# A change to a kernel

A Trainium2 kernel in raw Bass. Each change is traced through the code before it is run; then its result is given, and at the end why.

## The inputs

From the reference program:

~~~python
D_MODEL = 1024
BATCH = 1
SEQ = 512
DEPTH = 2
DEC_BATCH = 8
DEC_SEQ = 8
PAST_LEN = 256
PAGE_SIZE = 128
D_ATTN = D_MODEL // 2
ATTN_HEAD_DIM = 64
N_ATTN_HEADS = D_ATTN // ATTN_HEAD_DIM
ATTN_SCALE = ATTN_HEAD_DIM ** -0.5
D_REC = D_MODEL - D_ATTN
REC_EXPAND = 128
N_REC_HEADS = D_REC // REC_EXPAND
REC_DV = D_REC // N_REC_HEADS
REC_CHUNK = 64
D_FF = 4 * D_MODEL
DILATED_PATTERNS = ((128, 1), (512, 4), (2048, 16))
MAX_WINDOW = max(w for w, _ in DILATED_PATTERNS)
BAND_BLOCK = 128
NUM_BUCKETS = 32
MAX_DISTANCE = MAX_WINDOW
RMS_EPS = 1e-6
NEG_INF = -1e30
MIN_FORGET = 1e-30
IN_COLS = 4 * D_REC + 3 * D_ATTN
kernel_name = "hymba_hgrn2_dilated_swa_decoder_step"
_drawn_inputs = setup_inputs
def setup_inputs(seed: int = 0) -> dict:
    key = jax.random.key(seed)
    ks = jax.random.split(key, 18)
    f32 = jnp.float32
    nrm = lambda k, shape, scale: scale * jax.random.normal(k, shape, f32)
    win = min(MAX_WINDOW, PAST_LEN)
    return {
        "x_prompt": nrm(ks[0], (BATCH, SEQ, D_MODEL), 1.0),
        "x_sample": nrm(ks[1], (DEC_BATCH, DEC_SEQ, D_MODEL), 1.0),
        "state_hgrn": nrm(ks[2], (DEPTH, DEC_BATCH, N_REC_HEADS, REC_EXPAND, REC_DV), 0.5),
        "cache_k": nrm(ks[3], (DEPTH, DEC_BATCH, win, N_ATTN_HEADS, ATTN_HEAD_DIM), 1.0),
        "cache_v": nrm(ks[4], (DEPTH, DEC_BATCH, win, N_ATTN_HEADS, ATTN_HEAD_DIM), 1.0),
        "rel_bias": nrm(ks[5], (NUM_BUCKETS, N_ATTN_HEADS), 0.5),
        "lb_raw": nrm(ks[6], (DEPTH, D_REC), 0.5),
        "w_in": nrm(ks[7], (DEPTH, D_MODEL, IN_COLS), D_MODEL ** -0.5),
        "w_out": nrm(ks[8], (DEPTH, D_MODEL, D_MODEL), D_MODEL ** -0.5),
        "w_up": nrm(ks[9], (DEPTH, D_MODEL, D_FF), D_MODEL ** -0.5),
        "w_down": nrm(ks[10], (DEPTH, D_FF, D_MODEL), D_FF ** -0.5),
        "g_mix_pre": 1.0 + nrm(ks[11], (DEPTH, D_MODEL), 0.02),
        "g_mix_post": 1.0 + nrm(ks[12], (DEPTH, D_MODEL), 0.02),
        "g_mlp_pre": 1.0 + nrm(ks[13], (DEPTH, D_MODEL), 0.02),
        "g_mlp_post": 1.0 + nrm(ks[14], (DEPTH, D_MODEL), 0.02),
        "g_rec_out": 1.0 + nrm(ks[15], (DEPTH, D_REC), 0.02),
        "g_attn_out": 1.0 + nrm(ks[16], (DEPTH, D_ATTN), 0.02),
    }
def setup_inputs(seed=0):
    import zlib
    import numpy as np
    out = dict(_drawn_inputs(seed))
    spreads = {}
    factors = {'g_mix_post': 3.021,
     'g_mlp_pre': 3.179,
     'g_mlp_post': 9.603,
     'g_rec_out': 18.788,
     'g_attn_out': 10.838}
    for name, (base, spread) in spreads.items():
        noise = np.random.default_rng([zlib.crc32(name.encode()), seed]).standard_normal(out[name].shape)
        drawn = base * np.exp(spread * noise) if base else spread * noise
        out[name] = __import__('jax').numpy.asarray(drawn.astype(out[name].dtype))
    for name, factor in factors.items():
        out[name] = (out[name] * factor).astype(out[name].dtype)
    return out
~~~

## The kernel

This version passes the check below. Parts that the changes do not touch are left out, as marked.

~~~python
from collections import namedtuple
from contextlib import ExitStack
import numpy as np
import concourse.bass as bass
from concourse import mybir
F32 = mybir.dt.float32
F32R = mybir.dt.float32r
U8 = mybir.dt.uint8
ALU = mybir.AluOpType
ACT = mybir.ActivationFunctionType
AX = mybir.AxisListType
P = 128
DEPTH, D, FF = 2, 1024, 4096
TP, NB, TB = 512, 8, 8
TS = NB * TB
TT = TP + TS
KC = D // P
HR, HA, DH = 4, 8, 64
HP = HA // 2
# ... lines 20 to 31 left out
RING = 4
WIDE = (320, 256)
# ... lines 34 to 36 left out
Out = namedtuple("Out", "n l ph i kind h k tile loads last ev evn")
KINDS = ("F", "Q", "G", "I", "V", "QA", "K")
ORDER = (("F", "Q", "G", "QA", "K", "V", "I"), ("F", "Q", "G", "I", "QA", "K", "V"))
GEMM_BANKS = 2
AHEAD = 5
JB = ((4, 5, 6, 7), (0, 1, 2, 3))
# ... lines 43 to 48 stand in the diff
POST_AT = (18, 19, 21, 22, 24, 25)
SPREAD_BANKS = ((5, 6), (2, 7))
Q_ORDER = ((0, 1, 2, 3), (2, 3, 0, 1))
JOINT = (2, 3)
MIX = (0, 4, 1, 5, 2, 6, 3, 7)
HC = KC // 2
# ... lines 55 to 61 left out
BLOCK_AT = {E_A11: (0, 0), E_A22: (1, HC), E_A12: (0, HC), E_S3: (1, 0)}
SUM_AT = {E_S1: (2, 0), E_S2: (2, HC), E_S4: (3, 0)}
def phases():
    i_units = []
    for h in range(2):
        units = []
        for kind in ORDER[h]:
            o = KINDS.index(kind)
            if kind in ("I", "V"):
                for pair in range(2):
                    units.append(((4 * o + 2 * pair, 4 * o + 2 * pair + 1),
# ... lines 73 to 75 left out
        i_units.append(units)
    def o_units(h):
        return [((28 + k,), [("O", h, k, None)]) for k in range(KC)]
    def m_units(kind, q, halves):
        first = 36 + 16 * q + (8 if kind == "D" else 0)
# ... lines 81 to 83 left out
        ks = MIX if kind == "U" and q in JOINT else range(KC)
# ... lines 85 to 87 left out
    for name, kind, q, halves in (("U0A", "U", 0, (0,)), ("D0A", "D", 0, (0,))):
        seq.append((name, m_units(kind, q, halves)))
    u1 = m_units("U", 1, (0,))
    seq += [("U1A", u1[:U1_CUT]), ("OB", o_units(1)), ("U1A", u1[U1_CUT:])]
    for name, kind, q, halves in (("D1A", "D", 1, (0,)), ("U2", "U", 2, (0, 1)), ("D2", "J", 2, (0, 1)),
                                  ("U3", "U", 3, (0, 1)), ("D3", "J", 3, (0, 1)),
                                  ("U0B", "U", 0, (1,)), ("D0B", "D", 0, (1,)), ("U1B", "U", 1, (1,)), ("D1B", "D", 1, (1,))):
        seq.append((name, m_units(kind, q, halves)))
    return seq
def schedule():
    outs, loads, numbered, pairs, count = [], [], 0, 0, {"a": 0, "d": 0}
    for l in range(DEPTH):
        at = {}
        for ph, units in phases():
            for blocks, made in units:
                mine = tuple(range(len(loads), len(loads) + len(blocks)))
                loads += [l * BLOCKS + b for b in blocks]
                for j, (kind, h, k, tile) in enumerate(made):
                    if kind == "J":
                        outs.append(Out(-1, l, ph, at.get(ph, 0), kind, h, k, tile, mine, mine, "j", pairs))
# ... lines 108 to 114 stand in the diff
                                    mine if j == len(made) - 1 else (), ev, count[ev]))
                    at[ph] = at.get(ph, 0) + 1
    return outs, loads
def steps_at():
    at = {}
    def put(ph, i, *step):
        at.setdefault((ph, i), []).append(step)
# ... lines 122 to 274 left out
def norm_no(l, k, h):
    if k == 0:
        return h if l == 0 else 2 + 8 * (l - 1) + 5 + 2 * h
    return 2 + 8 * l + {1: 0, 2: 1, 3: 4}[k] + (1 if k == 3 and l == DEPTH - 1 else 2) * h
# ... lines 279 to 282 left out
    return o.kind == "U" and o.tile in JOINT
# ... lines 284 to 287 left out
def bank_of(o):
    return FIRST_BANKS[o.n] if o.n < len(FIRST_BANKS) else o.n % GEMM_BANKS
# ... lines 290 to 294 left out
def constants():
# ... lines 296 to 312 left out
    masks.append(left_of(1))
# ... lines 314 to 323 left out
class Steps:
# ... lines 325 to 329 left out
    def wait(self):
        self.eng.wait_ge(self.sem, self.n)
def build(nc, xT, w, par, lbr, relb, s0, kcT, vc, cst_d, msk_d, rel_d, yT, sp_o, kT_o, v_o, ss_o, rel_row, rel_scr):
    ctx = ExitStack()
    at = [1152]
    def place(name, shape, dt=F32, offset=None):
        size = int(np.prod(shape[1:])) * (1 if dt == U8 else 4)
        if offset is None:
            offset = at[0]
            at[0] += (size + 31) // 32 * 32
        return nc.alloc_sbuf_tensor_at(name, list(shape), dt, offset=offset)
    x = place("x", [P, KC, TT])
    raw = place("w_raw", [P, RING, KC, P])
    whi = place("w_high", [P, RING, KC, P], F32R)
    wlo = place("w_rest", [P, RING, KC, P], F32R)
    o_hh, o_hl, o_reg, o_key, o_vt, o_va = [], [], [], [], [], []
# ... lines 346 to 353 stand in the diff
            tiles.append(place(f"{name}{h}", shape, dt))
            if tiles is vt and h:
                at[0] += 4 * HP * TB
    o_f = at[0]
    at[0] += 4096
# ... lines 359 to 362 left out
    o_states = at[0]
# ... lines 364 to 378 left out
    prm = place("prm", [P, DEPTH, N_PAR])
    lb = place("lb", [P, DEPTH, HR])
    lbc = place("lbc", [P, 2, HR])
    lbi = place("lb_inv", [P, DEPTH, HR])
# ... lines 383 to 387 left out
    assert at[0] <= 229344, at[0]
# ... lines 389 to 396 left out
    def part(h, first):
        return o_reg[h] + 4 * WIDE[h] * first
    fz = [reg[h][:, 0:4, :] for h in range(2)]
    qq = [reg[h][:, 4:8, :] for h in range(2)]
    qa = [reg[h][:, 8:12, :] for h in range(2)]
    gg = [reg[h][:, 12:16, :] for h in range(2)]
    kb = [reg[h][:, 16:20, :] for h in range(2)]
# ... lines 404 to 414 stand in the diff
    t4_h = place("t4_high", [P, HC, n_a], F32R, offset=o_key[0] + 10240)
    t4_l = place("t4_rest", [P, HC, n_a], F32R, offset=o_key[1])
    t4_raw = place("t4_raw", [P, HC, n_a], offset=o_key[1])
    t2_hz = place("t2_high", [P, TS + HC * n_b], F32R, offset=o_key[1] + 5120)
    t2_l = place("t2_rest", [P, HC, n_b], F32R, offset=o_key[1] + 9472)
    t2_raw = place("t2_raw", [P, HC, n_b], offset=o_key[1] + 9472)
    ub = [place(f"u_b{e}", [P, 2, n_b], offset=o) for e, o in enumerate((o_key[0] + 15360, o_key[1] + 13568))]
    ua = place("u_a", [P, 2, 2, n_a], offset=o_states)
    s_tile = place("w_sums", [P, 3, HC, P], offset=o_states)
    t_parts = ((t4_h, t4_l, t4_raw, mix_a), (uh[1], ul[1], t1_raw, mix_b), (None, t2_l, t2_raw, mix_b), (t3_h, t3_l, t3_raw, mix_a))
    def t_high(i, c):
        return t2_hz[:, TS + n_b * c:TS + n_b * (c + 1)] if i == T2 else t_parts[i][0][:, c, t_parts[i][3]]
# ... lines 427 to 434 left out
    def entry_source(p, i):
        if i in SUM_AT and p % HC:
            return s_tile[:, sorted(SUM_AT).index(i)]
        slot, c = SUM_AT[i] if i in SUM_AT else BLOCK_AT[i]
        slot += 0 if i in SUM_AT else 2 * (p % 2)
        return raw[:, slot, c:c + HC, :]
    o_raw, o_sq, ao = fz, qq, qa
    kt = [place("k_tok0", [P, HR, 2, P], offset=part(1, 20)), place("k_tok1", [P, HR, 2, P], offset=part(0, 16))]
    a_sq = [place(f"att_sq{h}", [P, HP, WIDE[h]], offset=o_vt[h]) for h in range(2)]
    s_in = [place(f"s_in{a}", [P, NB, P], offset=o)
            for a, o in enumerate((o_f, o_hh[0], part(1, 12), part(1, 20)))]
    v_exp = place("v_exp", [P, NB, P], offset=o_hl[0])
    qx = [[place(f"q_mov{h}{g}", [P, 2, 3, WIDE[h] // 2], offset=part(1 - h, 20 - 4 * g)) for g in range(2)] for h in range(2)]
    kc = [place(f"kc{s}", [P, HP, PAST + TB], offset=o) for s, o in enumerate((part(0, 16), o_vt[1]))]
# ... lines 449 to 456 stand in the diff
    last_t = place("last_scaled", [P, KC, WIDE[1]], offset=part(0, 16))
    first_h = place("first_high", [P, KC, WIDE[0]], F32R, offset=part(0, 8))
    first_l = place("first_rest", [P, KC, WIDE[0]], F32R, offset=part(1, 0))
    first_x = place("first_x", [P, KC, WIDE[0]], offset=part(1, 10))
    rel_sb = place("rel_sb", [P, NREL], offset=o_key[1])
    rel_r = place("rel_r", [P, NREL], offset=o_vt[1])
    rel_l = place("rel_l", [P, HA], offset=o_vt[1] + 4 * NREL)
# ... lines 464 to 470 stand in the diff
             "qb", "s_done", "s_max", "p_exp", "p_t", "pt_there", "pv_done", "ao_there",
             "b_in00", "b_in01", "b_in10", "b_in11", "kc_in0", "kc_in1", "vc_in00", "vc_in01", "vc_in10", "vc_in11",
             "ss_done", "ss_max", "sp_exp", "sp_norm", "sp_t", "spt_there", "spv_done", "mo_set", "sel_done", "so_there",
             "a_sq", "a_den", "a_ms", "a_root", "a_inv", "a_spr", "a_scaled", "a_hi", "a_lo",
             "sq", "ssq", "n_ms", "n_root", "n_inv", "nap", "x_two", "h_hi", "h_even", "h_odd",
             "u_sq", "u_set", "j_sum", "j_hi", "j_lo", "j_done", "j_ev", "t_raw", "t_hi", "t_lo", "x_hi", "x_lo", "f_mul", "w_lo_0", "w_lo_1", "dv", "st_out", "k_out", "v_out", "y_out", "gained", "last_d", "w_hi_0"]
    S = {n: ctx.enter_context(nc.semaphore(n)) for n in names}
# ... lines 478 to 488 left out
    last_pair = {(o.l, o.k): o for o in outs if o.kind == "J" and o.tile == Q_ORDER[0][-1]}
    u_no, sq_no, split_u = {}, {}, []
    for o in outs:
        if o.kind == "U":
            u_no[o.l, o.h, o.k, o.tile] = len(u_no) + 1
            if not unsplit(o):
                sq_no[o.l, o.h, o.k, o.tile] = len(sq_no) + 1
                split_u.append(u_no[o.l, o.h, o.k, o.tile])
    made = {(o.l, o.kind, o.h, o.k, o.tile): o for o in outs}
    def evicted(l, kind, h, k, tile=None):
        o = made[l, kind, h, k, tile]
        return S["ev_" + o.ev], o.evn
# ... lines 501 to 510 left out
    def level_of(h, lv, g):
# ... lines 512 to 515 left out
        src = tot(h, lv - 1)
# ... lines 517 to 534 left out
    with nc.Block() as block:
        @block.sync
        def _(sp):
# ... lines 538 to 638 left out
            def k_store(l, h):
                sem, value = evicted(l, "K", h, HP - 1)
                sp.wait_ge(sem, value)
                c = slice(FIRST[h], FIRST[h] + WIDE[h])
                sp.dma_start(kT_o[l:l + 1, :, :, c].rearrange("o p j t -> p (o j) t"), key[h][:]).then_inc(S["k_out"], 16)
            def v_store(l, h):
                sem, value = evicted(l, "V", h, 1, len(TILES[h]) - 1)
# ... lines 646 to 675 left out
        def _(pool):
# ... lines 677 to 687 left out
            def lev(l, h, G, g):
                k = 2 * l + h
                for lv in ((1, 2), (3, 4), (5, 6), (7,))[G]:
                    if lv == 1:
                        if h and g == 0:
                            pool.wait_ge(S["s_out0"], 32 * l + 32)
                        pool.wait_ge(S["f_set"], 4 * k + 2 * g + 2)
# ... lines 695 to 717 left out
            def kc_own(l, p):
                if p:
                    pool.wait_ge(S["ss_done"], HP * l + p)
                else:
                    pool.wait_ge(S["k_t"], 4 * l + 2)
                    pool.wait_ge(*evicted(l, "K", 0, HP - 1))
                for s in range(2):
                    c = TB * (2 * p + s)
                    V.tensor_copy(kc[s][:, :, PAST:PAST + TB], key[0][:, :, c:c + TB]).then_inc(S["k_own"], 1)
# ... lines 727 to 743 left out
        def _(act):
            A = nc.scalar
            def high(v):
                act.wait_ge(S[f"w_in{v % RING}"], 16 * (v // RING + 1))
                A.activation(whi[:, v % RING], raw[:, v % RING], ACT.Copy).then_inc(S["w_hi"], 1)
            def half_high(p, i):
# ... lines 750 to 755 left out
                A.activation(half_block(whi, e), entry_source(p, i), ACT.Copy).then_inc(S["j_hi"], 1)
            def mix_high(l, q, c, which):
                n = HC * (len(JOINT) * l + JOINT.index(q)) + c
                for i in which:
                    act.wait_ge(S["t_raw"], 4 * n + T_SET[i])
                    A.activation(t_high(i, c), t_whole(i, c), ACT.Copy).then_inc(S["t_hi"], 1)
            def square(m, c, src, n):
                if c > 1:
                    act.wait_ge(S["ssq"], 7 * m + max(1, c - 2))
                elif m:
                    act.wait_ge(S["ssq"], 7 * m - 1 + c)
                A.activation(sqs[:, c % 2, 0:n], src, ACT.Square).then_inc(S["sq"], 1)
# ... lines 768 to 790 left out
            def pre(l, k, h, p):
# ... lines 792 to 797 left out
                for c in (2 * p, 2 * p + 1):
                    if (k, h) == (2, 0):
                        act.wait_ge(S["x_two"], 4 * (4 * l + h) + p + 1)
                        A.activation(hh[h][:, c, :], x[:, c, FIRST[h]:FIRST[h] + WIDE[h]], ACT.Copy, scale=gain[:, c:c + 1])\
                            .then_inc(S["h_hi"], 1)
                    else:
                        act.wait_ge(S["nap"], scaled_before(m) + c + 1)
                        A.activation(hh[h][:, c, :], (acc[h] if m else first_x)[:, c, :], ACT.Copy).then_inc(S["h_hi"], 1)
            uses = [(S["ev_a"], outs[0].evn), (S["ev_a"], outs[1].evn)]
            gates = [0]
            ups = [0]
            def evict(o):
                n = WIDE[o.h]
                src = ps[:, bank_of(o), 0:n]
                if o.kind == "U" and o.h == 0:
                    return
                act.wait_ge(S["blk"], o.n + 1)
                if o.kind == "F":
                    if o.n < N_FIRST:
                        act.wait_ge(S["f_mul"], o.n + 1)
                        src = tmp[:, o.n, 0:n]
                    A.activation(kb[o.h][:, o.k, :], src, ACT.Sigmoid, scale=-1.0)
                    A.activation(fz[o.h][:, o.k, :], src, ACT.Sigmoid).then_inc(S["ev_a"], 1)
                elif o.kind in ("Q", "G"):
# ... lines 822 to 824 left out
                    A.activation(tmp[:, s, 0:n], src, ACT.Sigmoid).then_inc(S["gate"], 1)
                    gates[0] += 1
                    uses[s] = (S["ev_d"], o.evn)
                elif o.kind == "U":
# ... lines 829 to 831 left out
                    A.activation(tmp[:, s, 0:n], src, ACT.Relu).then_inc(S["ev_a"], 1)
                elif o.kind in ("I", "V"):
                    if o.l and o.kind == "V" and o.k == 0 and o.tile == 0:
                        act.wait_ge(S["v_out"], 48 * o.l)
                    rows = TILES[o.h][o.tile][1]
# ... lines 837 to 851 stand in the diff
                    s = (gates[0] + ups[0]) % 2
                    ups[0] += 1
                    if unsplit(o):
                        uses[s] = (S["u_set"], u_no[o.l, 1, o.k, o.tile])
                        return
                    k = sq_no[o.l, o.h, o.k, o.tile] - 1
                    uses[s] = (S["u_sq"], k + 1)
                    act.wait_ge(S["ev_a" if o.h else "ev_d"], o.evn)
# ... lines 860 to 867 left out
                            act.wait_ge(S["k_out"], 32 * (o.l + 1))
                            act.wait_ge(S["v_out"], 48 * (o.l + 1))
                        A.activation(whole_u(o), tmp[:, s, 0:n], ACT.Square)
                    else:
                        A.activation(tmp[:, 2 + k % 2, 0:n], tmp[:, s, 0:n], ACT.Square)
# ... lines 873 to 882 stand in the diff
                free_for_queries(act, l, h, g)
                act.wait_ge(*evicted(l, "Q", h, 2 * g + 1))
                A.activation(qx[h][g][:, :, 0:2, :], qq[h][:, heads[g], :].rearrange("p a (t two) -> p a two t", two=2), ACT.Copy)\
                    .then_inc(S[f"qx_a{g}"], 1)
            def q_keep(l, h, G, g):
# ... lines 888 to 891 left out
                A.activation(moving(h, g, 0, cols, s), right(qq[h][:, heads[g], cols], s), ACT.Copy).then_inc(S[f"qx_a{g}"], 1)
            def q_low(l, h, G, g):
# ... lines 894 to 896 left out
                A.activation(moving(h, g, 1, cols, s), right(qq[h][:, heads[g], cols], s), ACT.Copy).then_inc(S[f"qx_a{g}"], 1)
            def k_t(l, h):
                for g in range(2):
                    act.wait_ge(S["k_t"], 4 * l + 2 * h + g + 1)
                    A.activation(kt[h][:, heads[g]], ps[:, 3 + g, :].rearrange("p (a c n) -> p a c n", a=2, c=2), ACT.Copy)\
                        .then_inc(S["k_there"], 1)
                    if g == 1 and h == 0:
                        A.activation(kts[:], ps[:, 2, 0:2 * P], ACT.Copy).then_inc(S["k_there"], 1)
            def v_t(l):
                act.wait_ge(S["v_t"], l + 1)
                A.activation(vt[0][TS:P, 2, 0:2 * P], ps[TS:P, 6, 0:2 * P], ACT.Copy).then_inc(S["v_there"], 1)
            def out(l, h):
                for g in range(2):
                    act.wait_ge(S["o_done"], 4 * l + 2 * h + g + 1)
                    src = ps[:, 3 + g, :].rearrange("p (a t) -> p a t", a=2)
                    A.activation(o_raw[h][:, heads[g], pro(h)], src, ACT.Copy)
                    A.activation(o_sq[h][:, heads[g], pro(h)], src, ACT.Square).then_inc(S["o_there"], 1)
            def s_rd(l, e):
                act.wait_ge(S["s_rd"], HR * l + e + 1)
                A.activation(s_tok[:], ps[:, 2, 256:512], ACT.Copy).then_inc(S["tok_there"], 1)
            def s_o(l, e):
                if e == HR - 1:
                    act.wait_ge(S["s_o"], HR * l + HR)
                    src = ps[:, 2, 0:256].rearrange("p (a t) -> p a t", a=HR)
                    A.activation(o_raw[0][:, :, 0:TS], src, ACT.Copy)
                    A.activation(o_sq[0][:, :, 0:TS], src, ACT.Square).then_inc(S["o_there"], 1)
# ... lines 923 to 928 left out
            def r_spr(l, h, g):
# ... lines 930 to 936 left out
                A.activation(hh[h][:, heads[g], :], o_sq[h][:, heads[g], :], ACT.Copy).then_inc(S["r_hi"], 1)
# ... lines 938 to 946 left out
            def pt_(l, h, u):
                n, k = unit(l, h, u), (2 * h + u % 2 + 1) * P
                act.wait_ge(S["p_t"], n + 1)
                if h == 0:
                    src = ps[:, 7, 0:2 * k].rearrange("p (s n) -> p s n", s=2)
                else:
                    src = ps[:, 3:5, 0:k]
                A.activation(pt[h][:, :, 0:k], src, ACT.Copy).then_inc(S["pt_there"], 1)
            def pv(l, h, u):
                n = unit(l, h, u)
                act.wait_ge(S["pv_done"], n + 1)
                src = ps[:, 2 if h == 0 else 7, 0:P]
                A.activation(ao[h][:, u // 2, pro(h, u % 2)], src, ACT.Copy).then_inc(S["ao_there"], 1)
# ... lines 960 to 963 left out
            def s_pt(l, p):
                act.wait_ge(S["sp_t"], HP * l + p + 1)
                A.activation(pts[:, 0:2 * P], ps[:, 6, 0:256], ACT.Copy)
                A.activation(pts[0:TS, 2 * P:3 * P], ps[0:TS, 6, 256:384], ACT.Copy).then_inc(S["spt_there"], 1)
# ... lines 968 to 982 left out
            def a_spr(l, h, g):
                k = 4 * l + 2 * h + g
                act.wait_ge(S["a_scaled"], 2 * k + 2)
                A.activation(hh[h][:, HR + 2 * g:HR + 2 * g + 2, :], a_sq[h][:, heads[g], :], ACT.Copy).then_inc(S["a_hi"], 1)
            def x_high(c):
# ... lines 988 to 990 left out
                A.activation(first_h[:, c, :], x[:, c, 0:WIDE[0]], ACT.Copy, scale=gain[:, c:c + 1]).then_inc(S["x_hi"], 1)
# ... lines 992 to 1022 left out
            def pair_squares(o):
                for k in (2 * o.k, 2 * o.k + 1):
                    act.wait_ge(S["j_ev"], EVICTS * o.evn + (EV_X2 if k % 2 == 0 else EV_Y_A))
                    square(norm_no(o.l, 3, 0), k, acc[0][:, k, :], WIDE[0])
# ... lines 1027 to 1042 left out
            for o in outs:
                if o.kind == "J":
                    pair(o)
                    steps(o, table)
                    continue
                if o.kind != "D":
# ... lines 1049 to 1051 left out
                if o.kind == "U":
# ... lines 1053 to 1055 left out
                for v in o.last:
                    if N_SOON <= v < n_loads - RING:
                        act.wait_ge(S["blk"], o.n + 1)
                        if v + RING in pair_of and v % RING == RING - 1:
                            continue
                        if v + RING in pair_of:
                            for e in (2 * (v % RING), 2 * (v % RING) + 1):
# ... lines 1063 to 1069 stand in the diff
        def _(pe):
            held = {}
            def take(*keys):
                for k in keys:
                    if k in held:
                        pe.wait_ge(*held[k])
            def gemm(o):
                h, n, bank = o.h, WIDE[o.h], bank_of(o)
                for v in o.loads:
                    name, value = lo_of[v]
                    if v:
                        pe.wait_ge(S[name], value)
                take(bank)
                hi, lo = (first_h, first_l) if o.n < N_FIRST else (uh[h], ul[h]) if o.kind == "D" else (hh[h], hl[h])
                slot = o.loads[0] % RING
# ... lines 1085 to 1090 stand in the diff
                            t0, rows = TILES[h][o.tile]
                            last = pe.matmul(ps[0:rows, bank, 0:256].rearrange("p (s n) -> p s n", s=2),
                                             xt[:, c, t0:t0 + rows], wt[:, slot:slot + 2, c, :], **flags)
                        else:
                            last = pe.matmul(ps[:, bank, 0:n], wt[:, slot, c, :], xt[:, c, :], **flags)
                last.then_inc(S["blk"], 1)
                held[bank] = (S["ev_" + o.ev], o.evn)
            def normed(o, c):
# ... lines 1099 to 1102 left out
                k = 2 if o.kind == "U" else 0
# ... lines 1104 to 1112 left out
            def pair(o):
# ... lines 1114 to 1116 left out
                work = ((bx, slice(0, n_a), lambda c: (uh[0][:, c, :], ul[0][:, c, :])),
                        (bz, slice(0, n_a), lambda c: (t4_h[:, c, :], t4_l[:, c, :])),
                        (bx, slice(0, n_a), lambda c: (uh[0][:, HC + c, :], ul[0][:, HC + c, :])),
                        (bv, slice(0, n_b), lambda c: (uh[1][:, c, :], ul[1][:, c, :])),
                        (by_, mix_a, lambda c: (t_high(T2, c), t2_l[:, c, :])),
                        (bv, slice(0, n_b), lambda c: (uh[1][:, HC + c, :], ul[1][:, HC + c, :])),
                        (by_, slice(0, n_a), lambda c: (t3_h[:, c, :], t3_l[:, c, :])))
                for i, (bank, cols, moving_of) in enumerate(work):
# ... lines 1125 to 1171 left out
            def lev(l, h, G, g):
                k = 2 * l + h
                if G == 0:
                    if l == 0:
                        pe.wait_ge(S["c_in"], 64)
                    pe.wait_ge(S["f_set"], 4 * k + 2 * g + 2)
# ... lines 1178 to 1284 left out
            def s_upd(l, q):
                i, half = q // 2, q % 2
# ... lines 1287 to 1324 left out
            def pt_(l, h, u):
# ... lines 1326 to 1328 left out
                for s in range(2):
                    for j in range(i + 1):
                        dst = ps[:, 7, (s * (i + 1) + j) * P:(s * (i + 1) + j + 1) * P] if h == 0 else \
# ... lines 1332 to 1336 left out
            def pv(l, h, u):
# ... lines 1338 to 1342 left out
                bank, c0 = (2 if h == 0 else 7), 0
# ... lines 1344 to 1390 left out
            def s_sel(l, p):
# ... lines 1392 to 1394 left out
                for s in range(2):
                    dst = ps[:, 7, 0:TS].rearrange("p (j s t) -> p j s t", j=HP, s=2)[:, :, s, :]
# ... lines 1397 to 1438 left out
        def _(dve):
            V = nc.vector
            own = Steps(dve, S["dv"])
# ... lines 1442 to 1445 left out
            def sums(p, which):
                for n in which:
                    s1, s2, s4, s3 = (entry_source(p, e) for e in (E_S1, E_S2, E_S4, E_S3))
                    a11, a12, a22 = (entry_source(p, e) for e in (E_A11, E_A12, E_A22))
                    if n == 0:
# ... lines 1451 to 1460 left out
                        V.tensor_tensor(s1, s3, a22, ALU.add).then_inc(S["j_sum"], 1)
                    elif n == 1:
                        dve.wait_ge(S["j_sum"], 4 * p + 1)
                        V.tensor_tensor(s2, s1, a11, ALU.add).then_inc(S["j_sum"], 1)
                    elif n == 2:
                        dve.wait_ge(S["j_sum"], 4 * p + 2)
                        V.tensor_tensor(s4, s2, a12, ALU.add).then_inc(S["j_sum"], 1)
                    else:
                        dve.wait_ge(S["j_sum"], 4 * p + 1)
                        V.tensor_tensor(s3, s3, a11, ALU.add).then_inc(S["j_sum"], 1)
# ... lines 1471 to 1481 left out
            def mix(o):
# ... lines 1483 to 1494 left out
                V.tensor_tensor(t_whole(T2, c), four, t_whole(T1, c), ALU.add).then_inc(S["t_raw"], 1)
# ... lines 1496 to 1504 left out
            def pair(o):
# ... lines 1506 to 1510 left out
                if o.k == 0:
                    if opens:
                        dve.wait_ge(S["ev_d"], made[o.l, "D", 0, KC - 1, JOINT[0] - 1].evn)
                    else:
                        dve.wait_ge(S["j_ev"], EVICTS * p)
                for i in range(PRODUCTS):
# ... lines 1517 to 1519 left out
                    if i == 0:
# ... lines 1521 to 1527 left out
                        else:
                            V.tensor_tensor(b1, b1, prompt, ALU.add).then_inc(S["j_ev"], 1)
# ... lines 1530 to 1535 left out
                    elif i == 1:
                        dve.wait_ge(S["j_ev"], done + 1)
                        V.tensor_tensor(a2, a2, ps[:, bz, 0:n_a], ALU.add).then_inc(S["j_ev"], 1)
                    elif i == 2:
                        V.tensor_tensor(a1, a1, ps[:, bx, 0:n_a], ALU.add).then_inc(S["j_ev"], 1)
                    elif i == 3:
                        dve.wait_ge(S["j_ev"], done + EV_X)
                        V.tensor_tensor(b2, b2, ps[:, bv, 0:n_b], ALU.subtract).then_inc(S["j_ev"], 1)
# ... lines 1544 to 1546 left out
                    elif i == 5:
                        dve.wait_ge(S["j_ev"], done + EV_Y)
                        V.tensor_tensor(b1, b1, ps[:, bv, 0:n_b], ALU.add).then_inc(S["j_ev"], 1)
                    elif i == 6:
                        dve.wait_ge(S["j_ev"], done + EV_V)
                        V.tensor_tensor(a2, a2, ps[:, by_, 0:n_a], ALU.add).then_inc(S["j_ev"], 1)
                        V.tensor_tensor(b2, b2, ps[:, by_, mix_a], ALU.add).then_inc(S["j_ev"], 1)
                    at = i - (3 if o.k == 0 else 1)
# ... lines 1555 to 1582 left out
            def post(l, k, h, p):
# ... lines 1584 to 1594 left out
                for c in (2 * p, 2 * p + 1):
                    V.scalar_tensor_tensor(acc[h][:, c, :], acc[h][:, c, :], gain[:, c:c + 1], every[:, 0:n],
# ... lines 1597 to 1599 left out
                V.tensor_tensor(x[:, two, cols], x[:, two, cols], acc[h][:, two, :], ALU.add).then_inc(S["x_two"], 1)
            def last(l, p):
                two, cols = slice(2 * p, 2 * p + 2), slice(FIRST[1], TT)
                if p == 0:
                    dve.wait_ge(S["n_inv"], norm_no(l, 3, 1) + 1)
# ... lines 1605 to 1608 left out
                V.tensor_tensor(x[:, two, cols], x[:, two, cols], last_t[:, two, :], ALU.add).then_inc(S["last_d"], 1)
            def pre(l, k, h, p):
                m, n = norm_no(l, k, h), WIDE[h]
                gain = prm[:, l, KC * k:KC * k + KC]
                cols = slice(FIRST[h], FIRST[h] + n)
                to = acc[h] if m else first_x
# ... lines 1615 to 1620 left out
                if p:
                    for c in (2 * p - 2, 2 * p - 1):
                        dve.wait_ge(S["h_hi"], 8 * (4 * l + k + h) + c + 1)
                        done = S["h_odd" if c % 2 else "h_even"]
                        if (k, h) == (2, 0):
                            V.scalar_tensor_tensor(hl[h][:, c, :], x[:, c, cols], gain[:, c:c + 1], hh[h][:, c, :].bitcast(F32),
                                                   ALU.mult, ALU.subtract).then_inc(done, 1)
                        else:
                            V.tensor_tensor(hl[h][:, c, :], to[:, c, :], hh[h][:, c, :].bitcast(F32), ALU.subtract)\
                                .then_inc(done, 1)
            def f_scaled(o):
                dve.wait_ge(S["blk"], o.n + 1)
# ... lines 1633 to 1641 stand in the diff
                        dve.wait_ge(S["s_out0"], 32 * o.l + 32)
                    dve.wait_ge(S["gate"], n_gate[0])
                    dst = (qq if o.kind == "Q" else gg)[o.h][:, o.k, :]
                    V.tensor_tensor(dst, src, tmp[:, gate_slot[o.n], 0:n], ALU.mult).then_inc(S["ev_d"], 1)
                elif o.kind == "U" and o.h == 0:
                    if o.k == 0 and o.tile == 0:
                        dve.wait_ge(S["n_inv"], norm_no(o.l, 2, o.h) + 1)
                    if slot_user[o.n]:
                        dve.wait_ge(*slot_user[o.n])
# ... lines 1651 to 1656 stand in the diff
                    at_q = Q_ORDER[o.h].index(o.tile)
                    if at_q and o.k == 0 and Q_ORDER[o.h][at_q - 1] in JOINT:
# ... lines 1659 to 1665 stand in the diff
            def after(o):
                n = WIDE[o.h]
                if o.kind == "F":
                    dve.wait_ge(S["ev_a"], o.evn)
                    if o.l == 0 and o.h == 0 and o.k == 0:
# ... lines 1671 to 1673 left out
                    own(V.tensor_scalar(f, f, one, lb[:, o.l, o.k:o.k + 1], ALU.mult, ALU.add))
                    V.tensor_scalar(k, k, one, None, ALU.mult)
                    own.wait()
                    V.tensor_scalar(f, f, MIN_FORGET, None, ALU.max).then_inc(S["f_set"], 1)
                elif o.kind == "U":
                    if unsplit(o):
# ... lines 1680 to 1682 left out
                        dve.wait_ge(S["ev_a"], o.evn)
# ... lines 1684 to 1697 left out
                    V.tensor_tensor(ul[o.h][:, o.k, :], whole, uh[o.h][:, o.k, :].bitcast(F32),
                                    ALU.subtract).then_inc(S["u_set"], 1)
                elif o.kind == "O" or (o.kind == "D" and o.tile == Q_ORDER[o.h][-1]):
                    m = norm_no(o.l, 1 if o.kind == "O" else 3, o.h)
# ... lines 1702 to 1712 left out
            def lower():
                dve.wait_ge(S["lb_exp"], 1)
                own(V.tensor_tensor(lbc[:, 0, :], lb[:, 0, :], lb[:, 1, :], ALU.add))
                own.wait()
                own(V.reciprocal(lbc[:, 1, :], lbc[:, 0, :]))
                own.wait()
                own(V.tensor_tensor(lb[:], lb[:], lbc[:, 1:2, :].broadcast_to([P, DEPTH, HR]), ALU.mult))
                own.wait()
                own(V.tensor_tensor(lbc[:, 0, :], lb[:, 0, :], lb[:, 1, :], ALU.add))
                own.wait()
                own(V.tensor_tensor(lb[:, 1, :], lbc[:, 0, :], lb[:, 0, :], ALU.subtract))
                own.wait()
                own(V.memset(lb[:, 0, :], 0.0))
                own.wait()
                own(V.tensor_scalar(lbi[:], lb[:], -1.0, 1.0, ALU.mult, ALU.add))
                own.wait()
# ... lines 1729 to 1732 left out
            def q_odd(l, h, G, g):
                free_for_queries(dve, l, h, g)
                dve.wait_ge(*evicted(l, "Q", h, 2 * g + 1))
                dve.wait_ge(S["f_set"], 4 * (2 * l + h) + 2 * g + 2)
# ... lines 1737 to 1752 left out
            def lev(l, h, G, g):
# ... lines 1754 to 1791 left out
                if G == 0:
# ... lines 1793 to 1807 left out
                    own.wait()
# ... lines 1809 to 1815 left out
                own.wait()
                own(fill(1, 3 * G - 1, 2 * s))
                own.wait()
                fill(2, 3 * G, 2 * s).then_inc(S[f"sc_set{g}"], 1)
            def upd(l, h):
                for a in range(HR):
# ... lines 1822 to 1826 left out
                    for c in range(2):
                        t = 2 * h + c
                        src = ps[:, 3 + g, o0 + c * P:o0 + c * P + P]
                        if t == 0:
                            ins = V.tensor_copy(states[:, a, 0, :], src)
                        else:
                            if c:
                                own.wait()
# ... lines 1835 to 1842 left out
            def s_upd(l, q):
                i, half = q // 2, q % 2
# ... lines 1845 to 1849 left out
                for m, a in enumerate((i, i + 2)):
# ... lines 1851 to 1853 left out
                    V.tensor_tensor(s, s, ps[:, 3 + m, :].rearrange("p (b v) -> p b v", b=4), ALU.add).then_inc(S["s_new"], 1)
# ... lines 1855 to 1871 left out
            def q_big(l, p):
# ... lines 1873 to 1875 left out
                dve.wait_ge(*evicted(l, "QA", 0, HP - 1))
                if n < 2:
                    dve.wait_ge(S["one_set"], 5)
                for e in range(2):
                    r = slice(DH * e, DH * e + DH)
                    for s in range(2):
                        dst = qbig[r, p % 2, s, :, 16 * s + TB * e:16 * s + TB * e + TB]
# ... lines 1883 to 1899 left out
            def s_sc(l, p):
# ... lines 1901 to 1904 left out
                V.tensor_tensor(ps_s[:, 0:PAST], ps[:, 5, 0:PAST], ts_cache[:], ALU.add).then_inc(S["ss_max"], 1)
# ... lines 1906 to 1913 left out
            def s_div(l, p):
# ... lines 1915 to 1917 left out
                own.wait()
# ... lines 1919 to 1960 left out
            V.tensor_tensor(wlo[:, 1], raw[:, 1], whi[:, 1].bitcast(F32), ALU.subtract).then_inc(S["w_lo_1"], 1)
# ... lines 1962 to 1966 left out
            V.tensor_tensor(lb[:], lb[:], lbc[:, 0:1, :].broadcast_to([P, DEPTH, HR]), ALU.subtract).then_inc(S["lb_set"], 1)
# ... lines 1968 to 2062 left out
~~~

## The check

Each version is built for the chip and then run in the instruction-level simulator with its race detector on. The run must end, and the outputs must be finite and agree with the reference within bounds. A version can fail by a data race, a semaphore race, a deadlock, NaN or inf, wrong values, a read of memory that it has not written, or a refusal by the build. The simulator fills memory that was never written with NaN and refuses most reads of bytes that still belong to an earlier tile.

## Change 1, to the kernel above

~~~diff
--- before.py
+++ after.py
@@ -43,6 +43,7 @@
 FIRST_BANKS = (0, 1, 3, 4, 2, 7)
 N_FIRST = 4
 N_SOON = 3
+PAIRED = ("QA", "K", "O", "D")
 EVICT = {"F": "a", "Q": "d", "I": "a", "V": "a", "QA": "a", "K": "a", "G": "d", "O": "a", "U": "d", "D": "d"}
 IB_CUT = 18
 U1_CUT = 2
@@ -108,7 +109,7 @@
                         pairs += 1
                         at[ph] = at.get(ph, 0) + 1
                         continue
-                    ev = "a" if kind == "U" and h else EVICT[kind]
+                    ev = "a" if kind == "U" and h else "d" if kind in PAIRED and h else EVICT[kind]
                     count[ev] += 1
                     numbered += 1
                     outs.append(Out(numbered - 1, l, ph, at.get(ph, 0), kind, h, k, tile, mine,
@@ -346,8 +347,13 @@
     hh, hl, reg, key, vt, va = [], [], [], [], [], []
     for h in range(2):
         n = WIDE[h]
-        for tiles, starts, name, shape, dt in ((hh, o_hh, "h_high", [P, KC, n], F32R), (hl, o_hl, "h_rest", [P, KC, n], F32R),
-                                               (reg, o_reg, "reg", [P, 24, n], F32), (key, o_key, "key", [P, HP, n], F32),
+        if h:
+            o_pair = at[0]
+            h_pair = place("h_pair", [P, KC, 2, n], F32R)
+            hh.append(h_pair[:, :, 0, :])
+            hl.append(h_pair[:, :, 1, :])
+        split = () if h else ((hh, o_hh, "h_high", [P, KC, n], F32R), (hl, o_hl, "h_rest", [P, KC, n], F32R))
+        for tiles, starts, name, shape, dt in (*split, (reg, o_reg, "reg", [P, 24, n], F32), (key, o_key, "key", [P, HP, n], F32),
                                                (vt, o_vt, "v_tok", [P, 3 - h, 512], F32),
                                                (va, o_va, "va_tok", [P, 3 - h, 512], F32)):
             starts.append(at[0])
@@ -404,11 +410,12 @@
     sc = [place(f"sc{h}", [P, HR, 256], offset=part(h, 20)) for h in range(2)]
     scs = place("scs", [P, HR // 2, TS], offset=part(0, 20) + 4096)
     acc = [reg[h][:, 0:8, :] for h in range(2)]
-    uh = [place(f"u_high{h}", [P, KC, WIDE[h]], F32R, offset=part(h, 8)) for h in range(2)]
-    ul = [place(f"u_rest{h}", [P, KC, WIDE[h]], F32R, offset=part(h, 16)) for h in range(2)]
+    u_pair = place("u_pair", [P, KC, 2, WIDE[1]], F32R, offset=part(1, 8))
+    uh = [place("u_high", [P, KC, WIDE[0]], F32R, offset=part(0, 8)), u_pair[:, :, 0, :]]
+    ul = [place("u_rest", [P, KC, WIDE[0]], F32R, offset=part(0, 16)), u_pair[:, :, 1, :]]
     n_a, n_b = WIDE
     mix_a, mix_b = slice(TS, n_a), slice(0, n_b)
-    t1_raw = place("t1_raw", [P, HC, n_b], offset=part(1, 16))
+    t1_raw = place("t1_raw", [P, HC, 2, n_b], offset=part(1, 8))[:, :, 1, :]
     t3_h = place("t3_high", [P, HC, n_a], F32R, offset=o_key[0])
     t3_l = place("t3_rest", [P, HC, n_a], F32R, offset=o_key[0] + 5120)
     t3_raw = place("t3_raw", [P, HC, n_a], offset=o_key[0] + 5120)
@@ -449,8 +456,8 @@
     vcs = [[place(f"vc{i}{s}", [P, 2, 512], offset=o) for s, o in enumerate(two)]
            for i, two in enumerate(((o_hh[0] + 16 * WIDE[0], o_hl[0] + 16 * WIDE[0]), (o_va[1], part(1, 8))))]
     mo = [place(f"mo{i}", [P, 2, P], offset=o_key[1] + 2048 * i) for i in range(2)]
-    prob = [place("prob0", [P, 2, 256], offset=o_key[1]), place("prob1", [P, 2, 512], offset=o_hh[1] + 4096)]
-    pt = [place("prob_t0", [P, 2, 256], offset=o_key[1] + 2048), place("prob_t1", [P, 2, 512], offset=o_hl[1] + 4096)]
+    prob = [place("prob0", [P, 2, 256], offset=o_key[1]), place("prob1", [P, 2, 512], offset=o_pair + 8192)]
+    pt = [place("prob_t0", [P, 2, 256], offset=o_key[1] + 2048), place("prob_t1", [P, 2, 512], offset=o_pair + 12288)]
     bias = [[place(f"bias0_{s}", [P, 2, 256], offset=o_va[1] + 2048 * s) for s in range(2)],
             [place(f"bias1_{s}", [P, 2, 512], offset=o) for s, o in enumerate((o_vt[0], o_f))]]
     last_g = place("last_gained", [P, KC, WIDE[1]], offset=part(0, 8))
@@ -464,7 +471,7 @@
     ps = ctx.enter_context(nc.psum_tensor("ps", [P, 8, 512], F32))
     names = ["x_part0", "x_part1", "x_part2", "x_part3", "x_in1", "c_in", "l_in", "p_in", "one_set", "lb_set", "lb_exp", "rel_mm", "rel_cp", "row_in", "tab_in",
              "ts_in", "w_in0", "w_in1", "w_in2", "w_in3", "w_hi", "w_lo_p", "w_lo_d", "blk", "ev_a", "ev_d",
-             "f_set", "gate", "lv0", "lv1", "q_up0", "q_up1", "k_up0", "k_up1", "t_up0", "t_up1", "sc_set0", "sc_set1",
+             "f_set", "gate", "half", "lv0", "lv1", "q_up0", "q_up1", "k_up0", "k_up1", "t_up0", "t_up1", "sc_set0", "sc_set1",
              "qx_a0", "qx_a1", "qx_d0", "qx_d1", "k_t", "k_there", "u_done", "st_done", "o_done", "o_there",
              "v_wide", "su_done", "s_dec", "s_new", "s0_in0", "s0_in1", "s0_in2", "s0_in3", "s_out0", "s_out1", "v_t", "v_there", "k_own", "own_done", "s_rd", "tok_there", "s_o",
              "r_ms", "r_root", "r_inv", "r_spr", "r_mul", "r_scaled", "r_hi", "r_lo",
@@ -837,15 +844,16 @@
                     dst = (vt if o.kind == "I" else va)[o.h]
                     A.activation(dst[0:rows, o.tile, 256 * o.k:256 * o.k + 256], ps[0:rows, bank_of(o), 0:256],
                                  ACT.Copy).then_inc(S["ev_a"], 1)
-                elif o.kind == "QA":
-                    A.activation(qa[o.h][:, o.k, :], src, ACT.Copy).then_inc(S["ev_a"], 1)
-                elif o.kind == "K":
-                    if o.l and o.k == 0:
+                elif o.kind in ("QA", "K", "O"):
+                    if o.kind == "K" and o.l and o.k == 0:
                         act.wait_ge(S["k_out"], 32 * o.l)
-                    A.activation(key[o.h][:, o.k, :], src, ACT.Copy).then_inc(S["ev_a"], 1)
-                elif o.kind == "O":
-                    square(norm_no(o.l, 1, o.h), o.k, src, n)
-                    A.activation(acc[o.h][:, o.k, :], src, ACT.Copy).then_inc(S["ev_a"], 1)
+                    dst = {"QA": qa, "K": key, "O": acc}[o.kind][o.h][:, o.k, :]
+                    if o.h:
+                        A.activation(dst, ps[:, bank_of(o), n:2 * n], ACT.Copy).then_inc(S["half"], 1)
+                    else:
+                        if o.kind == "O":
+                            square(norm_no(o.l, 1, o.h), o.k, src, n)
+                        A.activation(dst, src, ACT.Copy).then_inc(S["ev_a"], 1)
             def after(o):
                 n = WIDE[o.h]
                 if o.kind == "U":
@@ -873,10 +881,10 @@
                     if mixed_u(o) and o.h == 0:
                         A.activation((t3_h if o.k < HC else t4_h)[:, o.k % HC, 0:TS], tmp[:, s, 0:TS], ACT.Square)
                     A.activation(uh[o.h][:, o.k, :], tmp[:, s, 0:n], ACT.Square).then_inc(S["u_sq"], 1)
-                elif o.kind == "D" and o.tile == Q_ORDER[o.h][-1]:
+                elif (o.kind == "D" and o.tile == Q_ORDER[o.h][-1]) or (o.kind == "O" and o.h):
                     act.wait_ge(S["ev_d"], o.evn)
-                    square(norm_no(o.l, 3, o.h), o.k, acc[o.h][:, o.k, :], n)
-                    if o.h and o.l == DEPTH - 1:
+                    square(norm_no(o.l, 3 if o.kind == "D" else 1, o.h), o.k, acc[o.h][:, o.k, :], n)
+                    if o.kind == "D" and o.h and o.l == DEPTH - 1:
                         A.activation(last_g[:, o.k, :], acc[1][:, o.k, :], ACT.Copy, scale=prm[:, o.l, 3 * KC + o.k:3 * KC + o.k + 1])\
                             .then_inc(S["gained"], 1)
             def q_odd(l, h, G, g):
@@ -1063,7 +1071,7 @@
                                 half_high(pair_of[v + RING] // HC * HC + e // PRODUCTS, e % PRODUCTS)
                         else:
                             high(v + RING)
-                if o.kind == "D":
+                if o.kind in ("D", "O"):
                     after(o)
                 steps(o, table)
         @block.tensor
@@ -1085,6 +1093,17 @@
                 for c in range(KC):
                     if (o.ph, o.i) in ready:
                         ready[o.ph, o.i](o, c)
+                    if h and o.kind in PAIRED:
+                        both = u_pair if o.kind == "D" else h_pair
+                        if c < KC - 1:
+                            pe.matmul(ps[:, bank, :].rearrange("p (s n) -> p s n", s=2), whi[:, slot, c, :], both[:, c, :, :],
+                                      start=(c == 0), stop=False)
+                            pe.matmul(ps[:, bank, 0:n], wlo[:, slot, c, :], hi[:, c, :], start=False, stop=False)
+                        else:
+                            pe.matmul(ps[:, bank, 0:n], wlo[:, slot, c, :], hi[:, c, :], start=False, stop=False)
+                            last = pe.matmul(ps[:, bank, :].rearrange("p (s n) -> p s n", s=2), whi[:, slot, c, :],
+                                             both[:, c, :, :], start=False, stop=True)
+                        continue
                     for i, (wt, xt) in enumerate(((wlo, hi), (whi, lo), (whi, hi))):
                         flags = dict(start=(c == 0 and i == 0), stop=(c == KC - 1 and i == 2))
                         if o.kind in ("I", "V"):
@@ -1633,9 +1652,11 @@
                 V.tensor_tensor(tmp[:, o.n, 0:WIDE[0]], ps[:, bank_of(o), 0:WIDE[0]], every[:, 0:WIDE[0]], ALU.mult)\
                     .then_inc(S["f_mul"], 1)
             n_gate = [0]
+            n_half = [0]
             def evict(o):
                 n = WIDE[o.h]
                 src = ps[:, bank_of(o), 0:n]
+                low = ps[:, bank_of(o), n:2 * n] if o.h and o.kind in PAIRED else None
                 if o.kind in ("Q", "G"):
                     n_gate[0] += 1
                     if o.kind == "G" and o.h and o.k == 0:
@@ -1651,6 +1672,12 @@
                     dve.wait_ge(S["blk"], o.n + 1)
                     V.scalar_tensor_tensor(tmp[:, gate_slot[o.n], 0:n], src, 0.0, every_u[:, 0:n], ALU.max, ALU.mult)\
                         .then_inc(S["ev_d"], 1)
+                elif o.kind in ("QA", "K", "O"):
+                    if o.h:
+                        n_half[0] += 1
+                        dve.wait_ge(S["half"], n_half[0])
+                        dst = {"QA": qa, "K": key, "O": acc}[o.kind][1][:, o.k, :]
+                        V.tensor_tensor(dst, dst, src, ALU.add).then_inc(S["ev_d"], 1)
                 elif o.kind == "D":
                     dve.wait_ge(S["blk"], o.n + 1)
                     dst = acc[o.h][:, o.k, :]
@@ -1659,7 +1686,11 @@
                         dve.wait_ge(S["j_ev"], EVICTS * HC * len(JOINT) * (o.l + 1))
                     elif at_q and o.k == 0:
                         dve.wait_ge(S["ev_d"], made[o.l, "D", o.h, KC - 1, Q_ORDER[o.h][at_q - 1]].evn)
-                    if at_q == 0:
+                    if o.h:
+                        own(V.tensor_tensor(dst, dst, low, ALU.add))
+                        own.wait()
+                        V.tensor_tensor(dst, dst, src, ALU.add).then_inc(S["ev_d"], 1)
+                    elif at_q == 0:
                         V.tensor_copy(dst, src).then_inc(S["ev_d"], 1)
                     else:
                         V.tensor_tensor(dst, dst, src, ALU.add).then_inc(S["ev_d"], 1)
~~~

### Trace

1. Hunks in order.
 - `PAIRED` is a new tuple of four kinds.
 - `schedule` gives QA, K, O, D with h=1 `ev="d"`, which renumbers `evn` on `ev_a` and `ev_d`.
 - h=1 `hh`/`hl` become views of `h_pair` [P,8,2,256]. `o_hh` and `o_hl` keep one entry each.
 - `uh[1]`/`ul[1]` become views of `u_pair` at part(1,8). `t1_raw` is moved to match.
 - `prob1` and `prob_t1` go to `o_pair`+8192 and +12288.
 - Semaphore `half` is added.
 - ACT `evict` copies PSUM columns 256:512 for h=1 QA/K/O. ACT `after` squares O for h=1, and the ACT loop calls `after` for O.
 - PE `gemm` gets a two-matmul form with 512 moving columns.
 - DVE `evict` gains the QA/K/O branch and a two-add D branch.

2. PE arithmetic, h=1, n=256. At c=0, `whi` × `both[:,0,:,:]` with start=True writes 0:256 (hi·hi) and 256:512 (hi·lo); then `wlo` × `hi` adds to 0:256. A middle trip c=3 does the same without start. At c=7 `wlo` comes first, then the 512-column matmul with stop=True, and `last` is bound there. Does `first_mm` lose a partial sum? It is given only on the first matmul, and that one writes all 512 columns, so every later matmul finds its bits set and adds. All three products are present: 0:n + n:2n equals the former sum. The output is 512 fp32 = 2048 bytes, one bank, the limit in the Trainium skill's PSUM page. The moving operand is a 128×512 fp32r view, also within the limit.

3. Does the combined matmul read `lo` before it is ready? `ready[o.ph, o.i](o, c)`, where it is called, stands ahead of both matmuls and was the only wait inside the chunk loop ahead of the three former products of chunk c. The old first matmul read only `hi`, but no wait stood between the three. The gate is therefore the same.

4. `h_pair` bytes: 8·2·256·4 = 16384, equal to two old 8192-byte tensors, so later offsets do not move and the limit is unaffected. Chunk c has hi at 2048c and lo at 2048c+1024. `hh[1][:, heads[g], :]` becomes [P,2,256] with a larger step, which is a legal free-dim pattern. `o_hh[1]` and `o_hl[1]` no longer exist; the printed users (`s_in`, `v_exp`, `vcs`) index 0, and both h=1 users were rewritten. Unprinted placements cannot be judged.

5. Overlay of `prob1` and `prob_t1`. Each is 2·512·4 = 4096 bytes. `prob1` now covers chunks 4,5 (hi and lo) and `prob_t1` chunks 6,7. Formerly `prob1` lay on hi 4..7 and `prob_t1` on lo 4..7. Could `a_spr` with g=1, writing hi chunks 6,7, hit `prob_t1` while PE still reads it? Its wait `S["a_scaled"] >= 2k+2` covers pairs 2,3, whose `ao` data come through `pv_done`; pairs 2 and 3 (`u // 2`) include the last units. So the reads of `pt` are over. The g=0 write to hi chunks 4,5 lands on `prob1`, as formerly on its first half.
 At the other end, old `prob1` covered hi chunks that the last in-projection gemm reads to its final matmul. Whatever gates that write already covers the whole gemm, and `prob_t1` follows `prob1`. The gating line itself is left out.

6. `u_pair`: 16384 bytes at part(1,8), 1024 bytes per slot, slots 8..23, the same span as the old `uh[1]`+`ul[1]`. `acc[1]` is slots 0..7, no overlap. `t1_raw` [P,4,2,256] at part(1,8), index 1, coincides with `ul[1]` chunks 0..3, the same relation as before. Among the earlier tenants of these slots, `gg`, `kb`, `sc1`, `s_in`, `vcs[1][1]` and `qx[0]` belong to mixing work; U writes them only from U2, after OB. O's h=1 gemm consumes the finished recurrent and attention output, so those uses of half 1 precede. `whole_u` is left out.

7. QA/K/O eviction chain. ACT waits `blk >= o.n+1`, copies low to `dst`, increments `half`. DVE waits `half >= n_half`, adds `src`, increments `ev_d`. Trips: first h=1 QA, half=1; QA k=3, half=4; K k=0, half=5; then O k=0..7 gives 9..16 in layer 0; layer 1 ends at 32. One engine increments in the order the other counts, so no foreign increment can meet the wait. ACT's read of the bank ends before DVE's begins, hence no bank collision. PE's next use takes `held[bank]=(S["ev_d"], o.evn)`, which follows both reads. The DVE add has one PSUM input and one SBUF input, which is legal.

8. Buffer reuse under the new writer. K with l=1, k=0 still waits `k_out` on ACT before the copy; the DVE add is ordered behind it by `half`. `k_store` uses `evicted`, which picks `ev_d` from `o.ev`. Could a reader use an `ev_a` count from V as proof that K is done? The proof from ACT's own order would now be lost. The printed readers name their own kind; the h=1 score waits are left out. Among `ev_d` counts, ORDER[1] puts QA before K, so a wait on K also covers QA.

9. O squares. Formerly ACT squared PSUM; now `after` waits `ev_d >= o.evn` and squares `acc[1][:, k]`. ACT is at O k after its copy; DVE needs only `half` and its own queue position, so neither waits on something behind the other. `square` at c=2 needs `ssq >= 7m+1`, whose inputs are squares 0 and 1, already issued. This is the D sequence. For h=0 O, `after` falls through both branches and the square stays in `evict`, so no double increment of `sq`. DVE's later rescaling in `post` follows the norm, which needs all eight squares, so ACT's read of `acc[1]` is over.

10. D with h=1 drops the `at_q == 0` copy. Would it add to stale `acc`? Q_ORDER[1]=(2,3,0,1), and quarters 2,3 are emitted as J (`"D2", "J"`). Only tiles 0 and 1 reach this branch, at_q = 2 and 3. At tile 0, k=0 the `j_ev` wait covers all pair additions; at tile 1 the `ev_d` wait on tile 0, k=7 does. The two adds to `dst` are separated by `own`/`own.wait()`, a semaphore wait, which the Trainium skill's VectorE page names among the things that remove the stale read in a same-engine read-after-write. `ev_d` is on the second add.

11. Does moving evictions onto DVE close a cycle? PE unit o+2 now waits for DVE at o, which first runs earlier steps. Q, G and U with h=0 already place DVE in that position. The step table is mostly unprinted, so a DVE step waiting on a later PE slot is not shown, nor is it excluded.

12. Weighing. No printed line fails. The riskiest new access is DVE's read-add on `dst` and PSUM after ACT's copy, closed by `dve.wait_ge(S["half"], n_half[0])`. Next is the moved `prob_t1`, closed by `a_scaled` for g=1. Remaining risk lies in unprinted waits naming `ev_a`, which would race or hang. The forecast is a pass.

Verdict before the run: it passes the check (chance of passing: 80 in 100).

### Result

The version passed the check. It also gave the right result on a Trainium2 chip.

## Why change 1 passed

A near version read memory that it had not written, or went out of bounds:

~~~text
RuntimeError: Attempt to read data for sbuf tensor t1_raw_108 (id: 65) accessed memory that's potentially conflicting with
  - u_pair_105 (line 341, 
~~~

From that version to this one:

~~~diff
--- before.py
+++ after.py
@@ -416,5 +416,5 @@
     n_a, n_b = WIDE
     mix_a, mix_b = slice(TS, n_a), slice(0, n_b)
-    t1_raw = place("t1_raw", [P, HC, n_b], offset=part(1, 16))
+    t1_raw = place("t1_raw", [P, HC, 2, n_b], offset=part(1, 8))[:, :, 1, :]
     t3_h = place("t3_high", [P, HC, n_a], F32R, offset=o_key[0])
     t3_l = place("t3_rest", [P, HC, n_a], F32R, offset=o_key[0] + 5120)
~~~

The easiest break was the name `t1_raw`. The tuple `(uh[1], ul[1], t1_raw, mix_b)` groups T1's raw sums with the high and rest made from them, and the placements lay the raw sums on the bytes of the rest, so chunk c of `t1_raw` must be chunk c of `ul[1]`.

In the starting kernel both stood at `part(1, 16)`. The change interleaves the halves: in `u_pair`, chunk c has its high at 2048c and its rest at 2048c+1024 from `part(1, 8)`. The line `t1_raw = place("t1_raw", [P, HC, 2, n_b], offset=part(1, 8))[:, :, 1, :]` gives the same stride and offset, so chunks 0 to 3 fall on `ul[1]` chunks 0 to 3.

The near version kept `offset=part(1, 16)`. That is 8 slots of 1024 bytes further on, byte 8192, where `u_pair` chunk 4 begins. Four contiguous chunks, 4096 bytes, covered both halves of chunks 4 and 5. Those hold values that `pair` reads as `uh[1][:, HC + c, :]` and `ul[1][:, HC + c, :]`. The message names `t1_raw_108` and `u_pair_105` in conflict on a read; which instruction wrote is cut off, so likely a write through `u_pair` to chunk 4 or 5.

The rule is from the message and the task's check: most reads of bytes still owned by another tile are refused, and this one was.

The trace in hindsight. The forecast was right. Step 6 decided it: it recounted `u_pair` as slots 8 to 23 and found `t1_raw` index 1 on `ul[1]` chunks 0 to 3, the relation the near version lacked. The counts recompute: 16384 bytes, `half` at 4, 16 and 32, and at_q of 2 and 3 for tiles 0 and 1.

Step 5 rested on a left-out line ("Whatever gates that write already covers the whole gemm") and passed over the rest chunks 4 and 5, which now also lie under `prob1`. Step 8's score waits and step 11's step table were unprinted. The passing run in the simulator showed no race and no deadlock there, and the chip gave the right result. `whole_u` stayed unseen.

To carry over. When two tensors are interleaved into one, recompute every other name placed by offset over either of them, chunk by chunk. An overlay that must fall chunk by chunk on one of the interleaved tensors needs the new stride as well as the new start.
